# A change to a kernel

A Trainium2 kernel in Tile. Each change is traced through the code before it is run; then its result is given, and at the end why.

## The inputs

From the reference program:

~~~python
D_MODEL = 1024
BATCH = 1
SEQ = 256
DEPTH = 2
CHUNK = 64
Q_BLOCK = 128
RMS_EPS = 1e-6
CONV_WIDTH = 4
MLA_HEADS = 4
MLA_NOPE = 128
MLA_ROPE = 64
MLA_V = 128
MLA_QK_DIM = MLA_NOPE + MLA_ROPE
MLA_Q_RANK = 512
MLA_KV_RANK = 256
MLA_WIDTH = MLA_HEADS * MLA_V
MLA_SCALE = MLA_QK_DIM ** -0.5
ROPE_THETA = 10000.0
LRU_WIDTH = 512
LRU_BLOCKS = 8
LRU_BLOCK = LRU_WIDTH // LRU_BLOCKS
LRU_C = 8.0
GDN_HEADS = 4
GDN_DK = 128
GDN_DV = 128
GDN_WIDTH = GDN_HEADS * GDN_DV
D_MIX = MLA_WIDTH + LRU_WIDTH + GDN_WIDTH
IN_WIDTHS = (MLA_Q_RANK, MLA_KV_RANK, MLA_ROPE, LRU_WIDTH, LRU_WIDTH, GDN_HEADS * GDN_DK, GDN_HEADS * GDN_DK, GDN_WIDTH, GDN_WIDTH, GDN_HEADS, GDN_HEADS)
D_IN = sum(IN_WIDTHS)
D_FF_DENSE = 2816
N_EXPERTS = 8
TOP_K = 2
D_FF_EXPERT = 3584
N_DENSE = (DEPTH + 1) // 2
N_MOE = DEPTH // 2
kernel_name = "hybrid_mla_rglru_gdn_moe_trunk"
~~~

The reference program's inputs, by name, type and shape:

~~~text
x: float32 [1, 256, 1024]
positions: int32 [1, 256]
mix_norm: float32 [2, 1024]
w_in: float32 [2, 1024, 3912]
mla_q_norm: float32 [2, 512]
mla_w_uq: float32 [2, 512, 768]
mla_kv_norm: float32 [2, 256]
mla_w_ukv: float32 [2, 256, 1024]
mla_q_head_norm: float32 [2, 192]
mla_k_head_norm: float32 [2, 192]
mla_out_norm: float32 [2, 512]
lru_conv_w: float32 [2, 4, 512]
lru_conv_b: float32 [2, 512]
lru_w_a: float32 [2, 8, 64, 64]
lru_b_a: float32 [2, 512]
lru_w_x: float32 [2, 8, 64, 64]
lru_b_x: float32 [2, 512]
lru_lambda: float32 [2, 512]
lru_out_norm: float32 [2, 512]
gdn_conv_w: float32 [2, 4, 1536]
gdn_a_log: float32 [2, 4]
gdn_dt_bias: float32 [2, 4]
gdn_out_norm: float32 [2, 128]
w_out: float32 [2, 1536, 1024]
ffn_norm: float32 [2, 1024]
dense_w_gate: float32 [1, 1024, 2816]
dense_w_up: float32 [1, 1024, 2816]
dense_w_down: float32 [1, 2816, 1024]
router_w: float32 [1, 1024, 8]
moe_w_gate: float32 [1, 8, 1024, 3584]
moe_w_up: float32 [1, 8, 1024, 3584]
moe_w_down: float32 [1, 8, 3584, 1024]
~~~

## The kernel

This version passes the check below. Parts that the changes do not touch are left out, as marked.

~~~python
from contextlib import ExitStack
import numpy as np
import concourse.bass as bass
import concourse.tile as tile
from concourse import mybir
F32 = mybir.dt.float32
F32R = mybir.dt.float32r
BF16 = mybir.dt.bfloat16
I32 = mybir.dt.int32
AF = mybir.ActivationFunctionType
ALU = mybir.AluOpType
AX = mybir.AxisListType
PSUM = bass.MemoryType.PSUM
P = 128
D = 1024
S = 256
NT = S // P
KD = D // P
# ... lines 19 to 25 left out
KF = FF // P
NE = 8
FE = 3584
NG = FE // 512
# ... lines 30 to 52 left out
    1: """
        gdn_in! stats stats gdn_in stats! gdn_in gdn_in! gdn_in gdn_in gdn_in! gdn_in! gdn_in gdn_in gdn_in!
        gdn_in gdn_in gdn_in gdn_in gdn_in gdn_in! gdn_in! prm! misc gdn_in lru_in misc gdn gdn gdn! gdn!
        lru_in gdn gdn gdn! gdn! gdn gdn! gdn! gdn lru_in gdn! gdn! gdn! lru_in gdn lru_in! gdn! gdn gdn gdn
        lru_in gdn gdn! lru_in gdn! gdn! gdn! lru_in lru_out lru_out! lru_out lru_in lru_out mla_in! mla_in!
        lru_out lru_out lru_out! mla_in attn! mla_in! mla_in mla_in! mla_qkv mla_in mla_qkv! mla_qkv! mla_in
        mla_in mla_qkv mla_qkv mla_qkv mla_qkv mla_qkv zgate mla_qkv! mla_qkv mla_qkv mla_qkv mla_qkv!
        mla_qkv! mla_qkv mla_qkv attn attn! attn attn! mla_qkv attn! zgate attn attn! zgate attn! attn zgate
        zgate wo1 attn gdn_out! wo1 gdn_out! gdn_out wo1 attn! wo1 wo0 wo0 wo0 wo0 wo2! wo2 wo1 wo2! free
        wo2 wo0 wo2
    """.split(),
}
HL2 = 2
# ... lines 66 to 71 stand in the diff
GROUPS = ((1, 2), (3, 4), (5, 6), (7,))
YB = 6
PRM = [
    ("mixg", 8), ("ffng", 8), ("qng", 4), ("kvng", 2), ("lcw", 16), ("lcb", 4), ("lba", 4), ("lbx", 4),
    ("log", 4), ("gcw", 48), ("gog", 1), ("qhn", 1), ("khn", 1), ("qhr", 64), ("khr", 64), ("alog", 4),
    ("dtb", 4), ("mog", 512), ("wa", 512), ("wx", 512),
]
CST = [
    ("ident", 128), ("tri", 128), ("suf", 128), ("neg", 128), ("lev", 5 * 32), ("id32", 32), ("iota", 128), ("ifreq", 32),
    ("before", 64), ("lam", 8), ("rw", 64),
]
def _offsets(spec):
    o, r = {}, 0
# ... lines 85 to 91 left out
def body(tc, A, out, layers=DEPTH):
    nc = tc.nc
    V, SC, G, SY = nc.vector, nc.scalar, nc.gpsimd, nc.sync
    keep = tc.keep_in_program_order
    pinned = [False]
    class Ordered:
        def _emit(self, f, *a, **k):
            i = f(*a, **k)
            if pinned[0]:
                pinned[0] = False
                keep(i)
            return i
        def matmul(self, *a, **k):
            return self._emit(nc.tensor.matmul, *a, **k)
        def transpose(self, *a, **k):
            return self._emit(nc.tensor.transpose, *a, **k)
    T = Ordered()
    top = ExitStack()
    uid = [0]
    def nm(s):
        uid[0] += 1
        return f"{s}_{uid[0]}"
    def mk(pool, shape, dt, tag):
        return pool.tile(shape, dt, tag=tag, name=nm(tag))
    with top:
# ... lines 117 to 123 left out
        pgd = psum.enter_context(tc.tile_pool(name="pgd", bufs=3, space=PSUM))
        ptp = psum.enter_context(tc.tile_pool(name="ptp", bufs=2, space=PSUM))
        pmm = psum.enter_context(tc.tile_pool(name="pmm", bufs=3, space=PSUM))
        wide = [(pmm, "mm"), (pgd, "gd")]
        def x_split():
            return [mk(xp, [P, KD, S], F32R, x) for x in ("xh", "xl")]
# ... lines 130 to 134 left out
        def load_prm_rest(l):
            keep(SY.dma_start(prm[l][:, NPRM_A:NPRM], A["prm"][l][:, NPRM_A:]))
        def C(name):
            o, w = CST_OFF[name]
            return cst[:, o:o + w]
# ... lines 140 to 142 left out
        xT = mk(rawp, [P, 2048], F32, "raw").rearrange("p (k t) -> p k t", k=KD)
        load_prm(0)
        SY.dma_start(xT[:, :KD // 2], A["xT"][:, :KD // 2])
        posi = mk(cpool, [P, NT], I32, "posi")
        def load_cst():
            keep(SY.dma_start(cst, A["cst"]))
            keep(SY.dma_start(posi, A["pos"]))
# ... lines 150 to 153 left out
        ident = C("ident")
        def warm(pool, tag, n, kept=False):
            ps = mk(pool, [P, 512], F32, tag)
            for _ in range(n):
                i = T.matmul(ps[:, :P], lhsT=ones, rhs=ones, start=True, stop=True)
                if kept:
                    keep(i)
        def rsqrt_into(dst, src, scale, eps):
            n = list(src.shape)
            V.tensor_scalar(dst, src, scale, eps, ALU.mult, ALU.add)
            G.tensor_tensor(out=dst, in0=dst, in1=mhalf[:, 0:1].to_broadcast(n) if len(n) == 2 else
                            mhalf[:, 0:1].unsqueeze(2).to_broadcast(n), op=ALU.pow)
        def softplus_into(dst, x, n):
# ... lines 167 to 169 left out
            SC.activation(e, ax, AF.Exp, scale=-1.0)
# ... lines 171 to 185 left out
        def open_raw2():
            raw2 = top.enter_context(tc.tile_pool(name="raw2", bufs=RAW2))
            hl2.append(top.enter_context(tc.tile_pool(name="hl2", bufs=HL2)))
# ... lines 189 to 191 left out
        hl2, gp, head = [], [], []
        def ht_tile(tag):
            return gp[-1].tile([P, 512], F32R, tag=tag, name=nm(tag), bufs=2)
        def load(src, n=2048, halves=False):
            kind = head.pop(0) if head else "1"
            if kind not in "12":
# ... lines 198 to 201 left out
                else:
                    bufs = [ht_tile(x) for _ in range(2) for x in ("hth", "htl")]
                w = n // len(bufs)
                bufs = [b.bitcast(F32) for b in bufs]
                for q, b in enumerate(bufs):
# ... lines 207 to 212 left out
            if rawi[0] == 1 or halves:
                keep(SY.dma_start(t[:, :n // 2], src[:, :n // 2]))
                if rawi[0] == 1:
                    keep(SY.dma_start(xT[:, KD // 2:], A["xT"][:, KD // 2:]))
# ... lines 217 to 220 left out
        def split(pieces):
# ... lines 222 to 226 left out
            at = 0
            for w in pieces:
                c = slice(at, at + w.shape[1])
                at += w.shape[1]
                SC.activation(h[:, c], w, AF.Copy)
                V.tensor_tensor(out=lo[:, c], in0=w, in1=h[:, c].bitcast(F32), op=ALU.subtract)
            return h[:, :n], lo[:, :n]
        def chunk(src, nk, cols, halves=False):
            parts = []
            for half in early.pop() if early else load(src, nk * cols, halves):
# ... lines 237 to 240 left out
                parts += [(h[:, k], lo[:, k]) for k in range(kn)]
            return parts
# ... lines 243 to 246 left out
        def proj_steps(parts, xh, xl, pool, tag):
            ps = mk(pool, [P, 2, S], F32, tag)
            n = len(parts)
            for k, (h, lo) in enumerate(parts):
# ... lines 251 to 260 left out
        def proj(parts, xh, xl, pool, tag):
            g = proj_steps(parts, xh, xl, pool, tag)
# ... lines 263 to 267 left out
        warm(ptp, "tp", 24)
# ... lines 269 to 272 left out
        def setup():
            V.tensor_scalar_mul(lam_n, C("lam"), -1.0)
# ... lines 275 to 280 left out
            for t in range(NT):
                V.tensor_scalar_mul(ang[:, t], C("ifreq"), posf[:, t:t + 1])
            twopi = 2.0 * np.pi
            c1 = 6.28125
            c2 = float(np.float32(np.round((twopi - c1) * 2.0 ** 22) / 2.0 ** 22))
            c3 = float(np.float32(twopi - c1 - c2))
            magic = 12582912.0
            k = small.tile([P, NT, 32], F32, tag="rk", name="rk", bufs=1)
            V.tensor_scalar(k, ang, float(np.float32(1.0 / twopi)), magic, ALU.mult, ALU.add)
# ... lines 290 to 292 left out
            pi = float(np.nextafter(np.float32(np.pi), np.float32(0)))
            cosa = small.tile([P, NT, 32], F32, tag="cosa", name="cosa", bufs=1)
            V.tensor_scalar_add(cosa, ang, float(np.float32(np.pi / 2)))
            V.tensor_scalar(k, cosa, float(np.float32(np.pi)), -float(np.float32(twopi)), ALU.is_gt, ALU.mult)
# ... lines 297 to 300 left out
        def gain_split(xh, xl, gain):
            for k in range(KD):
                SC.activation(xh[:, k], xT[:, k], AF.Copy, scale=gain[:, k:k + 1])
                V.scalar_tensor_tensor(xl[:, k], xT[:, k], gain[:, k:k + 1], xh[:, k].bitcast(F32),
                                       ALU.mult, ALU.subtract)
# ... lines 306 to 311 left out
        def norm_stats(rbc, rtok, ps_pool, ps_tag):
            sq = mk(rawp, [P, 2048], F32, "raw")
            sqv = sq.rearrange("p (k t) -> p k t", k=KD)
            for k in range(0, KD, 2):
                SC.activation(sqv[:, k:k + 2], xT[:, k:k + 2], AF.Square)
            return token_stats(sqv, KD, 1.0 / D, rtok, rbc, ps_pool, ps_tag)
        def token_stats(sqv, nk, scale, rtok, rbc, ps_pool, ps_tag, to_sbuf=True):
            red = small.tile([P, S], F32, tag="red", name=nm("red"), bufs=1)
            if nk == KD:
# ... lines 321 to 330 left out
            rsqrt_into(rtok, ps[:, 0:NT], scale, EPS)
# ... lines 332 to 335 left out
            for t in range(NT):
                T.matmul(psb[:, t * P:(t + 1) * P], lhsT=rtok[:, t:t + 1].to_broadcast([P, P]), rhs=ident,
# ... lines 338 to 340 left out
            SC.activation(rbc, psb[:, :S], AF.Copy)
            return rbc
        def bc(ap, shape, axis):
            return ap.unsqueeze(axis).to_broadcast(shape)
        def mixer(l):
            with ExitStack() as st:
                st_m = st.enter_context(ExitStack())
                mp = st_m.enter_context(tc.tile_pool(name=f"mix{l}", bufs=1))
                def b2k(shape=None, tag="g2k", dt=F32, bufs=8):
                    return mp.tile(shape or [P, 4, P], dt, tag=tag, name=nm(tag), bufs=bufs)
                def yhl(tag):
                    return mk(yp, [P, 1024], F32R, "y").rearrange("p (k t) -> p k t", k=4)
                def m4k(tag="m4k", dt=F32, shape=None, bufs=9):
                    return mp.tile(shape or [P, 4, S], dt, tag=tag, name=nm(tag), bufs=bufs)
                def on_act(site):
                    return site in ON_ACT[l]
                def copy(site, dst, src, scale=None):
                    if on_act(site):
                        SC.activation(dst, src, AF.Copy, scale=1.0 if scale is None else scale)
                    elif scale is None:
                        V.tensor_copy(dst, src)
                    else:
                        V.tensor_scalar_mul(dst, src, scale)
                def by_head(site, dst, src, factor):
                    if on_act(site):
                        for h in range(HEADS):
                            SC.activation(dst[:, h], src[:, h], AF.Copy, scale=factor[:, h:h + 1])
# ... lines 368 to 382 left out
                def stats():
                    if l == 0:
                        load_cst()
                    yield from norm_stats(rbc, rtok, ptp, "tp")
                def w_in(i):
                    ps = yield from proj_steps(chunk(A["win"][l, i], KD, 256), xh, xl, pmm, "mm")
# ... lines 389 to 391 left out
                def conv4(cb, co, wname, blk0, bias=None):
                    w = R(l, wname)
                    for b in range(2):
                        c0 = (blk0 + b) * 4
                        SC.activation(co[:, b], cb[:, b, 0:S], AF.Identity, scale=w[:, c0:c0 + 1],
# ... lines 397 to 414 left out
                def w_out(part, yh, yl):
                    for half in range(2):
                        parts = chunk(A["wout"][l, 2 * part + half], 4, 512)
# ... lines 418 to 428 left out
                def misc():
                    rawm = mk(rawp, [P, 2048], F32, "raw")
                    SY.dma_start(rawm[:, :KD * 72], A["wmisc"][l])
                    mh, ml = split([rawm[:, :KD * 72]])
                    mh = mh.rearrange("p (k c) -> p k c", k=KD)
# ... lines 434 to 471 left out
                def gdn():
# ... lines 473 to 495 left out
                    for t in range(NT):
                        pg = mk(pgd, [P, HEADS, P], F32, "gd")
# ... lines 498 to 690 left out
                def lru_out():
# ... lines 692 to 701 left out
                    prb = yield from token_stats(ge, 4, 1.0 / 512, rl, True, ptp, "tp", to_sbuf=False)
# ... lines 703 to 705 left out
                def mla_in():
# ... lines 707 to 714 left out
                    def gsplit(src, nk, gname):
                        h = yhl("h")
                        lo = yhl("l")
                        for k in range(nk):
                            gcol_ = R(l, gname)[:, k:k + 1]
                            SC.activation(h[:, k], src[:, k], AF.Copy, scale=gcol_)
                            V.scalar_tensor_tensor(lo[:, k], src[:, k], gcol_, h[:, k].bitcast(F32),
                                                   ALU.mult, ALU.subtract)
# ... lines 723 to 728 left out
                    yield from token_stats(cq, 4, 1.0 / 512, rcq, None, ptp, "tp")
                    SC.activation(ckv[:, 0:2], ckv[:, 0:2], AF.Square)
                    yield from token_stats(ckv[:, 0:2], 2, 1.0 / 256, rkv, None, ptp, "tp")
# ... lines 732 to 735 left out
                def mla_qkv():
# ... lines 737 to 741 left out
                    for j, name in enumerate(("qhr", "khr")):
# ... lines 743 to 751 left out
                    def rope(x, nh, j, t):
# ... lines 753 to 757 left out
                        G.tensor_tensor(out=ro[:, :, 0], in0=m1[:, :, 0:32], in1=m2[:, :, 32:64], op=ALU.subtract)
                        G.tensor_tensor(out=ro[:, :, 1], in0=m1[:, :, 32:64], in1=m2[:, :, 0:32], op=ALU.add)
                        return ro.rearrange("p a b c -> p a (b c)")
                    def to_channels(site, src, n, dst, gain):
                        pt = mk(ptp, [P, n, P], F32, "tp")
                        for h in range(n):
                            T.transpose(pt[:, h], src[:, h * P:(h + 1) * P], ident)
                        copy(site, dst, pt, gain)
                    pb = mk(pgd, [P, NT, HEADS, 64], F32, "gd")
                    turned = []
                    for t in range(NT):
                        tsl = slice(t * P, (t + 1) * P)
# ... lines 770 to 796 left out
                    for t in range(NT):
                        tsl = slice(t * P, (t + 1) * P)
# ... lines 799 to 808 left out
                        s2 = small.tile([P, 64], F32, tag="s2k", name=nm("s2k"), bufs=1)
# ... lines 810 to 822 left out
                        ro = rope(tm[:, t, 0:64].unsqueeze(1), 1, 1, t)
                        kr = b2k([P, HEADS, 64], "rp", bufs=RP)
                        V.tensor_tensor(out=kr, in0=ro.to_broadcast([P, HEADS, 64]), in1=bc(n1, [P, HEADS, 64], 2),
# ... lines 826 to 828 left out
                def attn():
                    nonlocal ah, al
                    sm = m4k()
                    for t in range(NT):
                        nk = (t + 1) * P
                        tsl = slice(t * P, (t + 1) * P)
# ... lines 835 to 852 left out
                        for h in range(HEADS):
                            SC.activation(smv[:, h], smv[:, h], AF.Exp, bias=mx[:, h:h + 1], scale=SCALE,
# ... lines 855 to 857 left out
                        for kt in range(t + 1):
                            yield
                            pt = mk(ptp, [P, HEADS, P], F32, "tp")
                            for h in range(HEADS):
                                T.transpose(pt[:, h], sm[:, h, kt * P:(kt + 1) * P], ident)
                            copy("pT", pT[:, kt], pt)
# ... lines 864 to 881 left out
                        pt = mk(ptp, [P, HEADS, P], F32, "tp")
                        for h in range(HEADS):
                            T.transpose(pt[:, h], of[:, h * P:(h + 1) * P], ident)
                        SC.activation(ah[:, :, tsl], pt, AF.Copy)
                        V.tensor_tensor(out=al[:, :, tsl], in0=pt, in1=ah[:, :, tsl].bitcast(F32), op=ALU.subtract)
                def zgate():
# ... lines 888 to 892 left out
                    SC.activation(zs, zs, AF.Silu)
                def gdn_out():
# ... lines 895 to 897 left out
                    for t in range(NT):
                        tsl = slice(t * P, (t + 1) * P)
                        yield
                        pt = mk(ptp, [P, HEADS, P], F32, "tp")
                        for h in range(HEADS):
                            T.transpose(pt[:, h], gy[t][:, h], ident)
                        yt = b2k()
                        V.scalar_tensor_tensor(yt, pt, R(l, "gog"), zs[:, :, tsl], ALU.mult, ALU.mult)
                        SC.activation(gh[:, :, tsl], yt, AF.Copy)
                        V.tensor_tensor(out=gl[:, :, tsl], in0=yt, in1=gh[:, :, tsl].bitcast(F32), op=ALU.subtract)
# ... lines 908 to 941 left out
        def dense(l):
            with ExitStack() as st:
                fp = st.enter_context(tc.tile_pool(name=f"ffn{l}", bufs=1))
# ... lines 945 to 950 left out
                def gate(f, ps):
                    g1 = fp.tile([P, S], F32, tag="g1", name=nm("g1"), bufs=2)
                    V.tensor_tensor(out=g1, in0=ps[:, 0], in1=rbc, op=ALU.mult)
                    sg = fp.tile([P, S], F32, tag="sg", name=nm("sg"), bufs=2)
                    SC.activation(sg, g1, AF.Silu)
                    G.tensor_tensor(out=sg, in0=sg, in1=rbc, op=ALU.mult)
                    hd = fp.tile([P, S], F32, tag="hd", name=nm("hd"), bufs=2)
                    V.tensor_tensor(out=hd, in0=ps[:, 1], in1=sg, op=ALU.mult)
                    SC.activation(hh[:, f], hd, AF.Copy)
                    V.tensor_tensor(out=hl[:, f], in0=hd, in1=hh[:, f].bitcast(F32), op=ALU.subtract)
                waiting = []
                for f in range(KF):
                    waiting.append((f, proj(chunk(A["dgu"][f], KD, 256), xh, xl, *wide[f % 2])))
                    if f == 0:
                        stats = norm_stats(rbc, rtok, ptp, "tp")
# ... lines 966 to 973 left out
                for dp in range(4):
                    pd = [mk(pool, [P, S], F32, tag) for pool, tag in wide]
                    for k0 in range(0, KF, 8):
                        kn = min(8, KF - k0)
                        parts = chunk(A["ddn"][dp][:, k0 * 256:(k0 + kn) * 256], kn, 256)
                        for b in range(2):
                            for k in range(kn):
                                h, lo = parts[k]
# ... lines 982 to 986 left out
        def moe(l):
            psum.close()
            with ExitStack() as st:
                ep = st.enter_context(tc.tile_pool(name="moe", bufs=1))
                ptp = st.enter_context(tc.tile_pool(name="ptpe", bufs=2, space=PSUM))
                pgu = st.enter_context(tc.tile_pool(name="pgu", bufs=3, space=PSUM))
                pyp = st.enter_context(tc.tile_pool(name="pye", bufs=1, space=PSUM))
                rtok = mk(ep, [P, NT], F32, "ertok")
                acc = mk(ep, [P, NT, D], F32, "acc")
# ... lines 996 to 999 left out
                overi = mk(ep, [P, NE], I32, "overi")
                gain = mk(ep, [P, KD], F32, "gain")
                V.tensor_copy(gain, R(l, "ffng"))
                rwg = mk(ep, [P, KD, NE], F32, "rwg")
                V.tensor_tensor(out=rwg, in0=C("rw").rearrange("p (k e) -> p k e", k=KD), in1=bc(gain, [P, KD, NE], 2),
                                op=ALU.mult)
                idr = mk(ep, [P, P], F32R, "idr")
                V.tensor_copy(idr, ident)
                tri_b = mk(ep, [P, P], BF16, "tri_b")
                ones_b = mk(ep, [P, P], BF16, "ones_b")
                V.tensor_copy(tri_b, C("tri"))
                V.tensor_copy(ones_b, ones)
# ... lines 1012 to 1027 stand in the diff
                    for _, narrow in group:
                        dts = [F32] if narrow else [F32R, F32R]
                        xe.append([mk(yp, [P, 1024], dt, "y").rearrange("p (k c) -> p k c", k=KD) for dt in dts])
                    if first:
                        with tc.issue_after(oh_last.ins):
                            first()
# ... lines 1034 to 1042 stand in the diff
                                                   xe[j][0][:, kk].bitcast(F32), ALU.mult, ALU.subtract)
                    for kp in range(KD // per):
                        pg = mk(*((pyp, [P, per, n, P], F32, f"py{kp}") if first else (ptp, [P, per, n, P], F32, "tp")))
# ... lines 1046 to 1054 stand in the diff
                            evac(kp, pg, j)
                    def rest():
                        pt = mk(ptp, [P, n, S], F32, "tp")
                        for j in range(n):
                            for t in range(NT):
                                T.matmul(pt[:, j, t * P:(t + 1) * P], lhsT=oh[:, t, j], rhs=idr,
                                         start=True, stop=True)
                        SC.activation(ohT, pt, AF.Copy)
                        pr = mk(ptp, [P, n], F32, "tp")
                        for j in range(n):
                            for t in range(NT):
                                T.matmul(pr[:, j:j + 1], lhsT=oh[:, t, j].bitcast(F32), rhs=rtok[:, t:t + 1],
                                         start=t == 0, stop=t == 1)
                        V.tensor_copy(rs, pr)
                    return [(xe[j], ohT[:, j], rs[:, j:j + 1]) for j in range(n)], rest
                plog = mk(ptp, [P, NT, NE], F32, "tp")
                for k in range(KD):
                    for t in range(NT):
                        lg_last = T.matmul(plog[:, t], lhsT=xT[:, k, t * P:(t + 1) * P], rhs=rwg[:, k],
                                           start=k == 0 and t == 0, stop=k == KD - 1, skip_group_check=True)
# ... lines 1075 to 1077 left out
                lj = lg.unsqueeze(2).to_broadcast(sh)
                li = lg.unsqueeze(3).to_broadcast(sh)
# ... lines 1080 to 1083 left out
                V.tensor_tensor(out=eq, in0=lj, in1=li, op=ALU.is_equal)
                V.tensor_tensor(out=gt, in0=lj, in1=li, op=ALU.is_gt)
                V.tensor_tensor(out=eq, in0=eq, in1=C("before").rearrange("p (i j) -> p i j", i=NE)
                                .unsqueeze(1).to_broadcast(sh), op=ALU.mult)
# ... lines 1088 to 1091 left out
                ppos = mk(ptp, [P, NT, NE], F32, "tp")
# ... lines 1093 to 1096 left out
                def by_rows(hf, t):
                    pg = mk(pgu, [P, 512], F32, "gu")
                    for k in range(4):
                        T.transpose(pg[:, k * P:(k + 1) * P], xT[:, 4 * hf + k, t * P:(t + 1) * P], ident)
                    cs = slice(512 * hf, 512 * hf + 512)
                    SC.activation(xth[:, t, cs], pg, AF.Copy)
                    V.tensor_tensor(out=xtl[:, t, cs], in0=pg, in1=xth[:, t, cs].bitcast(F32), op=ALU.subtract)
                    SC.activation(acc[:, t, cs], pg, AF.Copy)
# ... lines 1105 to 1107 left out
                def more_rows():
                    with tc.issue_after(lg_last.ins):
                        for hf, t in ((0, 1), (1, 0), (1, 1)):
                            by_rows(hf, t)
                def late():
                    ssq = mk(ep, [P, NT, 2], F32, "ssq")
                    junk = mk(ep, [P, 512], F32, "junk")
                    for t in range(NT):
                        for hf in range(2):
                            SC.activation(junk, acc[:, t, 512 * hf:512 * hf + 512], AF.Square,
                                          accum_out=ssq[:, t, hf:hf + 1])
                    V.tensor_tensor(out=rtok, in0=ssq[:, :, 0], in1=ssq[:, :, 1], op=ALU.add)
                    rsqrt_into(rtok, rtok, 1.0 / D, EPS)
                    pcnt = mk(ptp, [P, NE], F32, "tp")
# ... lines 1122 to 1127 left out
                    for j in range(2):
                        V.tensor_scalar(pick[j], rank, float(j), None, ALU.is_equal)
# ... lines 1130 to 1132 left out
                    V.tensor_tensor(out=e2, in0=vals[1], in1=vals[0], op=ALU.subtract)
# ... lines 1134 to 1143 left out
                NO = NE - 1
# ... lines 1145 to 1150 left out
                def in_order(dst, src):
                    V.tensor_tensor(out=prod, in0=perm.unsqueeze(1).to_broadcast([P, NT, NO, NO]),
                                    in1=src[:, :, 1:NE].unsqueeze(2).to_broadcast([P, NT, NO, NO]), op=ALU.mult)
                    V.tensor_reduce(out=dst, in_=prod, axis=AX.X, op=ALU.add)
                def by_count(pcnt):
# ... lines 1156 to 1158 left out
                    order = mk(ep, [P, NO], F32, "order")
                    ci = cn[:, 1:NE].unsqueeze(2).to_broadcast(sq)
                    cj = cn[:, 1:NE].unsqueeze(1).to_broadcast(sq)
                    V.tensor_tensor(out=more, in0=ci, in1=cj, op=ALU.is_gt)
                    V.tensor_tensor(out=same, in0=ci, in1=cj, op=ALU.is_equal)
                    V.tensor_tensor(out=same, in0=same, in1=C("before").rearrange("p (i j) -> p i j", i=NE)[:, :NO, :NO],
                                    op=ALU.mult)
                    V.tensor_tensor(out=more, in0=more, in1=same, op=ALU.add)
                    V.tensor_reduce(out=order, in_=more, axis=AX.X, op=ALU.add)
                    V.tensor_scalar_add(order, order, 1.0)
                    iota = C("iota")[:, :NO]
                    V.tensor_tensor(out=perm, in0=order.unsqueeze(1).to_broadcast(sq),
                                    in1=iota.unsqueeze(2).to_broadcast(sq), op=ALU.is_equal)
                    eid = mk(ep, [P, 2, NO], F32, "eid")
                    for dst, src in ((eid[:, 0], iota), (eid[:, 1], cn[:, 1:NE])):
                        V.tensor_tensor(out=more, in0=perm, in1=src.unsqueeze(1).to_broadcast(sq), op=ALU.mult)
                        V.tensor_reduce(out=dst, in_=more, axis=AX.X, op=ALU.add)
# ... lines 1176 to 1197 stand in the diff
                def numbers():
                    _, got = nc.values_load_multi_w_load_instructions(
                        eidi[0:1, :], engines=(mybir.EngineType.SP,), min_val=1, max_val=NE - 1)
                    number.extend(got)
                def experts(again=None, skip=0):
                    chosen = list(range(NE)) if again is None else [again]
                    again = again is not None
                    with ExitStack() as s3:
                        raw_pools[:] = ring2
                        rawi[0] = len(ring2)
                        head[:] = () if again else list(HEAD)
                        hl_pools[:] = [hlp if x == "a" else hl2[0] for x in HLSEQ]
# ... lines 1210 to 1216 stand in the diff
                            for t in range(NT):
                                V.tensor_scalar_add(left[:, t:t + 1], slots[chosen[0]](t), -float(skip))
                            slots[chosen[0]] = lambda t: left[:, t:t + 1]
# ... lines 1220 to 1225 stand in the diff
                                    for hf in range(2):
                                        parts = take()
                                        for k in range(4):
                                            kk = 4 * hf + k
                                            for b in range(2):
                                                T.matmul(ps[HP * b:HP * b + HP, 256 * m:256 * m + 256],
                                                         lhsT=xe[0][:, kk, :HP], rhs=parts[k][:, 256 * b:256 * b + 256],
                                                         start=kk == 0, stop=kk == KD - 1)
                                    if m == 0:
                                        mid()
                                sg = sg[:, :256]
                                keep(SC.activation(sg, ps[:, :256], AF.Silu, scale=rs))
                                keep(V.scalar_tensor_tensor(sg, ps[:, 256:], rs, sg, ALU.mult, ALU.mult))
                                return sg
                            ps = []
                            for m in range(2):
                                ps.append(mk(pgu, [P, 512], F32, "gu"))
                                for hf in range(2):
                                    parts = take()
                                    for k in range(4):
                                        kk = 4 * hf + k
                                        mm3(ps[m], (xe[0][:, kk], xe[1][:, kk]), parts[k], kk == 0, kk == KD - 1)
                                if m == 0:
                                    mid()
                            keep(SC.activation(sg, ps[0], AF.Silu, scale=rs))
                            keep(V.scalar_tensor_tensor(sg, ps[1], rs, sg, ALU.mult, ALU.mult))
# ... lines 1252 to 1262 stand in the diff
                            keep(SC.activation(hth, pt, AF.Copy))
                            keep(V.tensor_tensor(out=htl, in0=pt, in1=hth.bitcast(F32), op=ALU.subtract))
                            return hth, htl
                        def down(i, gi, ht, py, mid=None):
                            for c in range(2):
                                if c and mid:
                                    mid()
                                parts = take()
# ... lines 1271 to 1283 stand in the diff
                            ohT = routed[i][1]
                            narrow = is_narrow(i)
# ... lines 1286 to 1304 stand in the diff
                                        SY.dma_start(out[t * P:(t + 1) * P, cs], acc[:, t, cs])
                        def fetch(group):
                            got, rest = gather([(slots[i], is_narrow(i)) for i in group])
                            rest()
                            return got
                        routed = dict(zip(chosen, fetch(chosen) if again else first0))
                        work = [(i, gi) for i in chosen for gi in range(NG) if is_narrow(i) or again]
                        broad = [(i, gi) for i in chosen for gi in range(NG) if not is_narrow(i) and not again]
                        at = [LEAD + j * (len(work) - LEAD) // len(broad) for j in range(len(broad))]
                        for j in reversed(range(len(broad))):
                            work.insert(at[j], broad[j])
                        coming = {} if again else {min(work.index((i, 0)) for i in g) - 2: g for g in GROUPS}
                        specs = []
                        def weights(name, i, *at):
                            if not i:
                                return A[name][(0, *at)]
# ... lines 1321 to 1327 stand in the diff
                        def fresh(name, i, at, nk, cols):
                            halves = not specs
                            if is_narrow(i):
                                got = []
                                for half in load(weights(name, i, *at), nk * cols, halves):
                                    for t in half:
                                        got += [t[:, c:c + cols] for c in range(0, t.shape[1], cols)]
                                return got
                            return chunk(weights(name, i, *at), nk, cols, halves)
                        def take():
                            while specs and len(ready) <= AHEAD:
                                if not again and taken[0] == LATE:
                                    finish()
                                if not number and ORDER[specs[0][1]] is not None:
                                    with tc.issue_after(loaded[-1].ins):
                                        numbers()
                                ready.append(fresh(*specs.pop(0)))
                                taken[0] += 1
                            return ready.pop(0)
                        last, pys, ht = None, {}, []
                        for n, (i, gi) in enumerate(work + [(None, None)]):
                            cur, ht = ht, []
                            def mid():
                                if last is not None:
                                    cur.extend(turn(last[0], last[2]))
                            if i is not None:
                                if n in coming:
                                    routed.update(zip(coming[n], fetch(coming[n])))
                                sg = gate_up(i, mid)
                            if last is not None:
                                li, lgi = last[:2]
                                if lgi == 0:
                                    pys[li] = [mk(pyp, [P, 512], F32, x)
                                               for x in (("py2",) if is_narrow(li) else ("py0", "py1"))]
                                py = pys[li]
                                down(li, lgi, cur, py, (lambda: ht.extend(turn(i, sg))) if (i, gi) == work[-1] else None)
                                if lgi == NG - 1:
                                    combine(li, py)
                            last = (i, gi, sg)
                number = []
                experts()
                rv = nc.values_load(cnt[0:1, 0:1], min_val=0, max_val=S)
# ... lines 1370 to 1376 stand in the diff
        for l in range(layers):
            mixer(l)
            if l % 2 == 0:
                dense(l)
            else:
                moe(l)
def layout(inp):
    f = {k: np.asarray(v) for k, v in inp.items()}
    c = np.ascontiguousarray
    L = DEPTH
    a = {}
    a["xT"] = c(f["x"][0].T.reshape(KD, P, S).transpose(1, 0, 2))
# ... lines 1389 to 1394 left out
    for l in range(L):
# ... lines 1396 to 1408 left out
        order = [w[:, j, h] for h in range(4) for j in (1, 0)] + [w[:, 2, h] for h in range(4)]
        put("gcw", np.stack(order, 0).transpose(2, 0, 1).reshape(P, 48))
# ... lines 1411 to 1430 left out
    putc("ident", np.eye(P))
# ... lines 1432 to 1438 left out
    putc("iota", row(np.arange(1, P + 1, dtype=np.float32)))
# ... lines 1440 to 1444 left out
    putc("rw", f["router_w"][0].reshape(KD, P, NE).transpose(1, 0, 2).reshape(P, 64))
# ... lines 1446 to 1448 left out
    seg = {n: np.arange(sp[q], sp[q + 1]) for q, n in enumerate(
# ... lines 1450 to 1453 left out
    a["win"] = c(w[:, :, perm].reshape(L, KD, P, 15, 256).transpose(0, 3, 2, 1, 4)).reshape(L, 15, P, 2048)
    misc = np.concatenate([seg[n] for n in ("kr", "ga", "gb")])
    a["wmisc"] = c(w[:, :, misc].reshape(L, KD, P, 72).transpose(0, 2, 1, 3)).reshape(L, P, KD * 72)
# ... lines 1457 to 1462 left out
    gu = np.stack([f["dense_w_gate"][0], f["dense_w_up"][0]], 1).reshape(KD, P, 2, KF, P)
    a["dgu"] = c(gu.transpose(3, 1, 0, 2, 4)).reshape(KF, P, 2048)
    a["ddn"] = c(f["dense_w_down"][0].reshape(KF, P, 4, 256).transpose(2, 1, 0, 3)).reshape(4, P, KF * 256)
    gu = np.stack([f["moe_w_gate"][0], f["moe_w_up"][0]], 0).reshape(2, NE, 2, 4, P, NG, 512)
    a["mgu"] = c(gu.transpose(1, 5, 0, 2, 4, 3, 6)).reshape(NE, NG, 2, 2, P, 2048)
    a["mdn"] = c(f["moe_w_down"][0].reshape(NE, KE // 2, 2, P, D).transpose(0, 1, 3, 2, 4)).reshape(
        NE, KE // 2, P, 2048)
    return a
def kernel(**inputs):
# ... lines 1472 to 1478 left out
    out = nc.dram_tensor("out", (S, D), F32, kind="ExternalOutput").ap()
# ... lines 1480 to 1482 left out
    return r.results[0]["out"].reshape(1, S, D)
~~~

## The check

Each version is built for the chip and then run in the instruction-level simulator with its race detector on. The run must end, and the outputs must be finite and agree with the reference within bounds. A version can fail by a data race, a semaphore race, a deadlock, NaN or inf, wrong values, a read of memory that it has not written, or a refusal by the build. The simulator fills memory that was never written with NaN and refuses most reads of bytes that still belong to an earlier tile. Tile gives a tile its slot at its first write; tiles of one tag take their slots in the order in which the code first writes them, while other ready work may be reordered; a deadlock over slots is found when the kernel is built.

## Change 1, to the kernel above

~~~diff
--- before.py
+++ after.py
@@ -66,6 +66,7 @@
 HL = 3
 LATE = 4
 HP = P // 2
+QP = P // 4
 NARROW = 4
 LEAD = 3
 ORDER = (None, 4, 0, 5, 1, 2, 6, 3)
@@ -1012,16 +1013,18 @@
                 def gather(group, first=None):
                     n = len(group)
                     per = 4 // n
-                    thin = n == 1 and group[0][1]
+                    thin = group[0][1] if n == 1 else 0
                     oh = mk(ep, [P, NT, n, P], F32R, "oh")
                     ohT = ep.tile([P, n, S], F32R, tag="ohT", name=nm("ohT"), bufs=2)
                     rs = ep.tile([P, n], F32, tag="rs", name=nm("rs"), bufs=2)
                     for t in range(NT):
                         for j, (slot, narrow) in enumerate(group):
                             if narrow:
+                                n_copies = P // narrow
                                 oh_last = V.tensor_scalar(
-                                    oh[:, t, j].rearrange("p (a c) -> p a c", a=2),
-                                    C("iota")[:, :HP].unsqueeze(1).to_broadcast([P, 2, HP]), slot(t), None, ALU.is_equal)
+                                    oh[:, t, j].rearrange("p (a c) -> p a c", a=n_copies),
+                                    C("iota")[:, :narrow].unsqueeze(1).to_broadcast([P, n_copies, narrow]),
+                                    slot(t), None, ALU.is_equal)
                             else:
                                 oh_last = V.tensor_scalar(oh[:, t, j], C("iota"), slot(t), None, ALU.is_equal)
                     xe = []
@@ -1034,9 +1037,9 @@
                     def evac(kp, pg, j):
                         for k in range(per):
                             kk = per * kp + k
-                            if group[j][1]:
-                                SC.activation(xe[j][0][:, kk, :HP], pg[:, k, j, :HP], AF.Copy,
-                                                    scale=gain[:, kk:kk + 1])
+                            w = group[j][1]
+                            if w:
+                                SC.activation(xe[j][0][:, kk, :w], pg[:, k, j, :w], AF.Copy, scale=gain[:, kk:kk + 1])
                                 continue
                             SC.activation(xe[j][0][:, kk], pg[:, k, j], AF.Copy, scale=gain[:, kk:kk + 1])
                             V.scalar_tensor_tensor(xe[j][1][:, kk], pg[:, k, j], gain[:, kk:kk + 1],
@@ -1046,9 +1049,9 @@
                         for k in range(per):
                             kk = per * kp + k
                             for q in range(2 * NT):
-                                T.matmul(pg[:, k, 0, :HP] if thin else pg[:, k].rearrange("p a b -> p (a b)"),
+                                T.matmul(pg[:, k, 0, :thin] if thin else pg[:, k].rearrange("p a b -> p (a b)"),
                                          lhsT=(xth, xtl)[q // NT][:, q % NT, kk * P:(kk + 1) * P],
-                                         rhs=oh[:, q % NT, 0, :HP] if thin else
+                                         rhs=oh[:, q % NT, 0, :thin] if thin else
                                          oh[:, q % NT].rearrange("p a b -> p (a b)"),
                                          start=q == 0, stop=q == 2 * NT - 1)
                         for j in range(n):
@@ -1176,22 +1179,23 @@
                     V.tensor_copy(eidi, eid[:, 0])
                     over = mk(ep, [P, NE], F32, "over")
                     V.tensor_scalar_add(over[:, 0:1], cn[:, 0:1], -float(HP))
-                    V.tensor_scalar_add(over[:, 1:1 + NARROW], eid[:, 1, :NARROW], -float(HP))
+                    V.tensor_scalar_add(over[:, 1:2], eid[:, 1, :1], -float(QP))
+                    V.tensor_scalar_add(over[:, 2:1 + NARROW], eid[:, 1, 1:NARROW], -float(HP))
                     V.tensor_scalar_add(over[:, 1 + NARROW:], eid[:, 1, NARROW:], -float(P))
                     V.tensor_scalar_max(over, over, 0.0)
                     V.tensor_copy(overi, over)
                     V.tensor_reduce(out=over[:, 0:1], in_=over, axis=AX.X, op=ALU.max)
                     V.tensor_copy(cnt, over[:, 0:1])
                     in_order(poss, posm)
-                def narrow_rank(i):
-                    return not i or ORDER[i] < NARROW
+                def room(i):
+                    return P if i and ORDER[i] >= NARROW else QP if ORDER[i] == 0 else HP
                 def place(i):
                     if not i:
                         return lambda t: posm[:, t, 0:1], lambda t: comb[:, t, 0:1], None
                     o = ORDER[i]
                     return lambda t: poss[:, t, o:o + 1], lambda t: combs[:, t, o:o + 1], o
                 warm(pyp, "py2", 3, True)
-                first0, rest0 = gather([(place(0)[0], True)], more_rows)
+                first0, rest0 = gather([(place(0)[0], HP)], more_rows)
                 def finish():
                     late()
                     rest0()
@@ -1210,7 +1214,7 @@
                         hli[0] = 0
                         gp.append(s3.enter_context(tc.tile_pool(name=nm("exp"), bufs=1)))
                         def is_narrow(i):
-                            return not again and narrow_rank(i)
+                            return 0 if again or room(i) == P else room(i)
                         slots = [place(i)[0] for i in range(NE)]
                         if again:
                             left = mk(gp[-1], [P, NT], F32, "left")
@@ -1220,6 +1224,22 @@
                         def gate_up(i, mid):
                             xe, _, rs = routed[i]
                             sg = gp[-1].tile([P, 512], F32, tag="esg", name=nm("esg"), bufs=2)
+                            if is_narrow(i) == QP:
+                                ps = mk(pgu, [P, 512], F32, "gu")
+                                for hf in range(2):
+                                    parts = [take(), take()]
+                                    for k in range(4):
+                                        kk = 4 * hf + k
+                                        for q in range(4):
+                                            T.matmul(ps[QP * q:QP * q + QP, :256], lhsT=xe[0][:, kk, :QP],
+                                                     rhs=parts[q // 2][k][:, 256 * (q % 2):256 * (q % 2) + 256],
+                                                     start=kk == 0, stop=kk == KD - 1)
+                                        if kk == 5:
+                                            mid()
+                                sg = sg[HP:, :256]
+                                keep(SC.activation(sg, ps[:HP, :256], AF.Silu, scale=rs[:HP]))
+                                keep(V.scalar_tensor_tensor(sg, ps[HP:, :256], rs[HP:], sg, ALU.mult, ALU.mult))
+                                return sg
                             if is_narrow(i):
                                 ps = mk(pgu, [P, 512], F32, "gu")
                                 for m in range(2):
@@ -1252,11 +1272,12 @@
                             return sg
                         def turn(i, sg):
                             n = 2 if is_narrow(i) else 4
-                            pt = mk(ptp, [P, n, P], F32, "tp")
+                            r = HP if is_narrow(i) == QP else 0
+                            pt = mk(ptp, [P, n, P - r], F32, "tp")
                             for k in range(n):
-                                T.transpose(pt[:, k], sg[:, k * P:(k + 1) * P], ident)
+                                T.transpose(pt[:, k], sg[:, k * P:(k + 1) * P], ident[r:, r:])
                             if is_narrow(i):
-                                ht = gp[-1].tile([P, n, P], F32, tag="hth", name=nm("htn"), bufs=2)
+                                ht = gp[-1].tile([P, n, P - r], F32, tag="hth", name=nm("htn"), bufs=2)
                                 keep(SC.activation(ht, pt, AF.Copy))
                                 return ht,
                             hth, htl = (ht_tile(x).rearrange("p (k c) -> p k c", k=4) for x in ("hth", "htl"))
@@ -1271,13 +1292,16 @@
                                 for k in range(2):
                                     f = 2 * c + k
                                     first, last = gi == 0 and f == 0, gi == NG - 1 and f == 3
-                                    for hf in range(2):
-                                        cs = slice(512 * hf, 512 * hf + 512)
-                                        if is_narrow(i):
-                                            T.matmul(py[0][HP * hf:HP * hf + HP],
-                                                     lhsT=ht[0][:, f % 2, HP * (f // 2):HP * (f // 2) + HP],
-                                                     rhs=parts[k][:, cs], start=first, stop=last)
-                                        else:
+                                    w = is_narrow(i)
+                                    if w:
+                                        cw = 8 * w
+                                        for q in range(P // w):
+                                            T.matmul(py[0][w * q:w * q + w, :cw],
+                                                     lhsT=ht[0][:, f % 2, w * (f // 2):w * (f // 2) + w],
+                                                     rhs=parts[k][:, cw * q:cw * q + cw], start=first, stop=last)
+                                    else:
+                                        for hf in range(2):
+                                            cs = slice(512 * hf, 512 * hf + 512)
                                             h, lo = parts[k]
                                             mm3(py[hf], (ht[0][:, f], ht[1][:, f]), (h[:, cs], lo[:, cs]), first, last)
                         def combine(i, py):
@@ -1286,19 +1310,20 @@
                             gates = place(i)[1]
                             yh = mk(hl2[0], [P, 1024], F32R, "h")
                             yl = mk(hl2[0], [P, 1024], F32R, "l")
-                            for hf in range(2):
-                                cs = slice(512 * hf, 512 * hf + 512)
-                                rows = slice(HP * hf, HP * hf + HP) if narrow else slice(0, P)
-                                ys = slice(0, 512) if narrow else cs
-                                if not (narrow and hf):
-                                    SC.activation(yh[:, ys], py[hf], AF.Copy)
-                                    V.tensor_tensor(out=yl[:, ys], in0=py[hf], in1=yh[:, ys].bitcast(F32),
-                                                    op=ALU.subtract)
+                            cw = 8 * narrow if narrow else 512
+                            for q in range(D // cw):
+                                cs = slice(cw * q, cw * q + cw)
+                                rows = slice(narrow * q, narrow * q + narrow) if narrow else slice(0, P)
+                                ys = slice(0, cw) if narrow else cs
+                                if not (narrow and q):
+                                    pyv = py[q][:, :cw]
+                                    SC.activation(yh[:, ys], pyv, AF.Copy)
+                                    V.tensor_tensor(out=yl[:, ys], in0=pyv, in1=yh[:, ys].bitcast(F32), op=ALU.subtract)
                                 for t in range(NT):
-                                    pc = mk(ptp, [P, 512], F32, "tp")
-                                    for q, yy in enumerate((yh, yl)):
+                                    pc = mk(ptp, [P, cw], F32, "tp")
+                                    for n, yy in enumerate((yh, yl)):
                                         T.matmul(pc, lhsT=ohT[rows, t * P:(t + 1) * P], rhs=yy[rows, ys],
-                                                 start=q == 0, stop=q == 1)
+                                                 start=n == 0, stop=n == 1)
                                     V.scalar_tensor_tensor(acc[:, t, cs], pc, gates(t), acc[:, t, cs],
                                                            ALU.mult, ALU.add)
                                     if i == work[-1][0]:
@@ -1321,7 +1346,10 @@
                             return A[name][(bass.ds(number[ORDER[i]], 1), *at)].rearrange("o p c -> (o p) c")
                         for w, before in zip(work + [None], [None] + work):
                             if w:
-                                specs += [("mgu", w[0], (w[1], m, hf), 4, 512) for m in range(2) for hf in range(2)]
+                                order = [(m, hf) for m in range(2) for hf in range(2)]
+                                if is_narrow(w[0]) == QP:
+                                    order = [(m, hf) for hf, m in order]
+                                specs += [("mgu", w[0], (w[1], *mh), 4, 512) for mh in order]
                             if before:
                                 specs += [("mdn", before[0], (2 * before[1] + c,), 2, 1024) for c in range(2)]
                         ready, taken = [], [0]
@@ -1370,7 +1398,7 @@
                 with tc.If(rv > 0):
                     for i in range(NE):
                         j = 1 + ORDER[i] if i else 0
-                        for skip in ((HP, HP + P) if not i else (HP if narrow_rank(i) else P,)):
+                        for skip in ((HP, HP + P) if not i else (room(i),)):
                             r = nc.values_load(overi[0:1, j:j + 1], min_val=0, max_val=S)
                             with tc.If(r > (P if skip > P else 0)):
                                 experts(i, skip)
~~~

### Trace

1. Hunks in order.
- `QP = P // 4` = 32.
- `gather`: `narrow` becomes a width (0, 32, 64); `oh` holds `P // narrow` copies; `thin`, `evac` and the gather matmul slice by that width.
- `over`: column 1 (rank 0) now subtracts 32; `room(i)` replaces `narrow_rank`; `first0` gets `HP`.
- `is_narrow` returns the width.
- `gate_up`: new QP branch; one "gu" bank, four quadrant groups, two `take()` results held, `sg[HP:, :256]`.
- `turn`: `pt` and `ht` become [128, 2, 64], identity `ident[64:, 64:]`.
- `down`: `py[0][w*q:w*q+w, :cw]`, with `cw` = 256 for QP.
- `combine`: `D // cw` trips, `pc` [128, cw] from tag "tp", `rows` of width `narrow`.
- `specs`: order of the "mgu" loads for QP.
- Overflow pass: `skip = room(i)`.

2. `room`. With `ORDER = (None, 4, 0, 5, 1, 2, 6, 3)`: i=0 gives `None == 0` false, so 64; i=1, 3, 6 give 128; i=2 gives 32; i=4, 5, 7 give 64. Only i=2 takes the new path. It sits in group (1, 2), so n=2, `thin` = 0, `per` = 2.

3. Which expert is rank 0? `more[i, j] = ci > cj`, summed over j, counts the experts with a smaller count, so `order` = 1 is the least loaded of experts 1..7. Those seven share at most 512 picks, so the least may exceed 32. Then `over[:, 1:2]` is positive, `j = 1 + ORDER[2]` = 1, and `experts(2, 32)` runs with `is_narrow` 0, `left = slot - 32`, matching `iota` 1..128. Tokens 33..160 are covered, and the minimum of seven is at most 73. Threshold and `skip` agree.

4. `gather`. `oh[:, t, 1]` is viewed as 4 × 32 against `iota[:, :32]`; all 128 columns are written. `evac` writes `xe[1][0][:, kk, :32]`; `gate_up` reads `xe[0][:, kk, :QP]`, the same bytes. `rest` gives `ohT` and `rs` 128 partitions, slot s repeated at s, s+32, s+64, s+96. Empty slots give zeros in `xe` and `rs`, and Silu(0) is finite.

5. `specs`. The first `order` is (0,0), (0,1), (1,0), (1,1). `[(m, hf) for hf, m in order]` swaps each pair: (0,0), (1,0), (0,1), (1,1). So for `hf` = 0, `parts` = [gate hf0, up hf0]; for `hf` = 1, [gate hf1, up hf1]. `parts[q // 2]` picks m as intended.

6. `gate_up` matmuls. q=0: partitions 0–31, gate columns 0–255; q=1: 32–63, gate 256–511; q=2: 64–95, up 0–255; q=3: 96–127, up 256–511. Can four `start=True` matmuls in one bank clear each other's bits? The Trainium skill, "PSUM — Partial Sum Buffer", says the zero region is the bank times the quadrants written, and groups in different quadrants are independent. Each output has M=32, one quadrant. All have K=128, the same row tile. kk runs 0..7 with start at 0 and stop at 7. `mid()` fires once, at kk=5, and its transposes go to a "tp" bank.

7. Ring pressure. Two loads are now held at once plus `AHEAD`; the matmuls that read them depend on no later load. `RAW2` and `AHEAD` are in lines left out, so the slot count cannot be formed.

8. The activations. `SC.activation(sg, ps[:HP, :256], AF.Silu, scale=rs[:HP])` reads partitions 0–63 and writes 64–127, with the scale on the input's partitions. The Trainium skill does not say whether ScalarE may shift by 64 partitions; both starts are quadrant-aligned. The next op has `ps[HP:]`, `rs[HP:]`, `sg` and the output all starting at 64: one PSUM tensor input, SBUF starts equal. Partition 64+s pairs gate columns 0–255 with up 0–255; 96+s pairs 256–511. `rs` repeats every 32, so the scales match.

9. `turn`. `sg` is [64, 256] at partition 64; `ident[64:, 64:]` is a 64×64 identity at partition 64, so both operands share a start. `pt[:, k]` is [128, 64]: column c<32 is token c with ff 128k+p, and column 32+s is ff 256+128k+p. Both transposes use row tile 64, and all of `pt` is written before the copy.

10. `down`. f=0..3: `ht[0][:, f % 2, 32*(f // 2):+32]` gives ff blocks 0, 128, 256, 384, in order. q=0..3 writes quadrant q, columns :256, from `parts[k][:, 256q:256q+256]`, covering 1024. `first` starts each quadrant once at gi=0, f=0. For w=64: `cw` = 512, q=0..1, the old indices.

11. `combine`, QP. `cw` = 256, four trips; at q=0 `py[0][:, :256]` is copied for all 128 partitions, all written in step 10; columns 256+ are never read. `rows` = 0:32, 32:64, 64:96, 96:128; `lhsT` and `rhs` start alike. Is a start of 96 legal? The Trainium skill, "TensorE: Matmul & The Clock Gate", lists tile positions 0/32/64/96 and measures 4× row packing; its remark on quadrant 3 concerns the `xbus_sel` table. Legal by that page; any stricter builder check is unseen. `cs` covers 0..1023 once, and `n` is local to `combine`.

12. Row tiles sharing a bank. The PSUM page warns that different row tiles must not write one bank together. `pc` has 2 slots: (q0,t0) A, (q0,t1) B, (q1,t0) A again, from another row tile. That write needs the release of the earlier tile, which waits for `V.scalar_tensor_tensor(acc[:, t, cs], pc, ...)`, which itself waits for the earlier matmuls. The same chain separates `pt` in `turn` from its slot's predecessor. A [128, 256] tile is still padded to a bank.

13. Output stores. `work[-1]` is (7, 6): `at[-1]` = 3 + 20·32//21 = 33, below 35, so narrow items stay last. Expert 7 keeps `cw` = 512, so the `out` DMA slices are unchanged. In `again`, `cw` = 512 and `py[q]` is py0, py1.

14. Space. No tile grows; "tp", "gu" and "py2" keep their banks, and no waits are removed.

15. Weighing. Indices, PSUM groups and first reads all close. The riskiest new access is the `combine` matmul from rows 96:128 into a reused "tp" slot, ordered by the `acc` update that reads the previous `pc`. What remains is a refusal over partition 96 or the shifted activation, then a slot deadlock from step 7; neither follows from printed lines. The forecast is a pass.

Verdict before the run: it passes the check (chance of passing: 66 in 100).

### Result

The version passed the check. It also gave the right result on a Trainium2 chip.

## Why change 1 passed

A near version failed with a data race:

~~~text
PsumBankConflict: PSUM bank conflict (core 0): PE WRITE(tp_1595_10140) and the earlier PE WRITE(tp_1595_10140) both use PSUM bank 1, partitions 0-31, and nothing orders them: the earlier instruction is PE instruction #6265 and engine PE is only synchronized with PE instructions through #6255. PSUM collision: two Tensor Engine matmuls from different row tiles (stationary operands at SBUF partitions 0 and 32, tiling mode 32x128) write the same PSUM bank quadrant (partitions 0-127 and 0-127) without ordering. The PE array runs different row tiles of one tiling mode concurrently; on trn2 this is NRT error 1004 (PSUM_COLLISION) at 4 or more fp32 columns per matmul and silently wrong sums at 1-2 c [cut]
~~~

From that version to this one:

~~~diff
--- before.py
+++ after.py
@@ -1311,23 +1311,18 @@
                             yh = mk(hl2[0], [P, 1024], F32R, "h")
                             yl = mk(hl2[0], [P, 1024], F32R, "l")
-                            for hf in range(2):
-                                cs = slice(512 * hf, 512 * hf + 512)
-                                if narrow:
-                                    ys = slice(0, 8 * narrow)
-                                    at = [(slice(narrow * q, narrow * q + narrow), ys) for q in range(P // narrow)]
-                                    at = at[hf * len(at) // 2:(hf + 1) * len(at) // 2]
-                                else:
-                                    ys, at = cs, [(slice(0, P), cs)]
-                                if not (narrow and hf):
-                                    pyv = py[hf][:, :ys.stop - ys.start]
+                            cw = 8 * narrow if narrow else 512
+                            for q in range(D // cw):
+                                cs = slice(cw * q, cw * q + cw)
+                                rows = slice(narrow * q, narrow * q + narrow) if narrow else slice(0, P)
+                                ys = slice(0, cw) if narrow else cs
+                                if not (narrow and q):
+                                    pyv = py[q][:, :cw]
                                     SC.activation(yh[:, ys], pyv, AF.Copy)
                                     V.tensor_tensor(out=yl[:, ys], in0=pyv, in1=yh[:, ys].bitcast(F32), op=ALU.subtract)
                                 for t in range(NT):
-                                    pc = mk(ptp, [P, 512], F32, "tp")
-                                    w = 512 // len(at)
-                                    for a, (rows, ys) in enumerate(at):
-                                        for q, yy in enumerate((yh, yl)):
-                                            T.matmul(pc[:, a * w:a * w + w], lhsT=ohT[rows, t * P:(t + 1) * P],
-                                                     rhs=yy[rows, ys], start=q == 0, stop=q == 1)
+                                    pc = mk(ptp, [P, cw], F32, "tp")
+                                    for n, yy in enumerate((yh, yl)):
+                                        T.matmul(pc, lhsT=ohT[rows, t * P:(t + 1) * P], rhs=yy[rows, ys],
+                                                 start=n == 0, stop=n == 1)
                                     V.scalar_tensor_tensor(acc[:, t, cs], pc, gates(t), acc[:, t, cs],
                                                            ALU.mult, ALU.add)
~~~

The weakest place was `combine` for the 32-wide expert, whose matmuls take `lhsT=ohT[rows, ...]` from four row tiles (0:32, 32:64, 64:96, 96:128). The rule stands in the Trainium skill, "PSUM — Partial Sum Buffer": different row tiles must not write one bank at the same time, and software must order them. The message states the same rule.

In the near version `at` held four row ranges, two per `hf`, and both wrote one `pc = mk(ptp, [P, 512], F32, "tp")` through `pc[:, a * w:a * w + w]` with `w` = 256. The columns were disjoint, but the bank was shared and only PE queue order lay between the writes. That fits the message: one tile `tp_1595_10140`, bank 1, stationary operands at partitions 0 and 32. The pair is likely a matmul from rows 0:32 and one from rows 32:64 at `hf` = 0. For width 64, `at` left one range per `pc`, so that path was safe.

The passing version makes `pc = mk(ptp, [P, cw], F32, "tp")` inside `for q in range(D // cw)`, so both matmuls of a tile share `rows`. A reused slot waits for `V.scalar_tensor_tensor(acc[:, t, cs], pc, ...)`, which waits for the earlier matmuls. The near version on a chip: not run.

The trace in hindsight. Step 12 decided it, with step 11: one row range per `pc`, and slot reuse ordered by the `acc` update. The counts hold: 512 // 7 = 73, 35 narrow and 21 broad items, `at[-1]` = 33.

Step 7 rested on `RAW2` and `AHEAD`, which are left out. Step 3 took slots as counting from 1, with `posm` written in left-out lines. Steps 8 and 11 left the builder's rules open.

The build and the chip run settle three doubts for these inputs: the activation from partitions 0–63 into 64–127, operands starting at partition 96, and the slots for two held loads. No message shows whether `experts(2, 32)` executed.

To carry over. When a change narrows a matmul's contraction to 32- or 64-row slices, list for each PSUM tile the start partitions of the operands that write it. Two different starts of one tiling mode that write the same PSUM bank quadrant need a wait or an explicit drain between them, or separate tiles, even when their columns are disjoint.
